# Hybrid GLA and SSD mixer, memory cross-attention and gated feed-forward layer

A Trainium2 kernel in Tile, and a series of changes to it. Each change is traced through the code, then its result is given.

The kernel walks the sequence in blocks of 512 tokens through three phases: a mixer with gated linear attention and SSD chunks that writes `mixT`, a cross-attention over memory (`x_mix`, `x_scores`, `x_values`), and a gated feed-forward (`fblock`). Weights and activations are split into a high and a low F32R part, and `three` forms a product of such parts with three matmuls that accumulate in PSUM. Side work is written as Python generators on the queues `side`, `back` and `nxt`, which `step` and `drain` advance between matmul groups, so those calls fix the order in which instructions are traced. Tiles come from tagged pools in PSUM and on the left and right side of SBUF, and a slot is released only after all accessors of its tile. Semaphores follow from the traced order of reads and writes, so a read traced before its producer is not held back for it.

## The inputs

The reference program's inputs, by name, type and shape:

~~~text
x_prompt: float32 [1, 2048, 1024]
x_sample: float32 [8, 4, 1024]
mem_prompt: float32 [1, 256, 1024]
state_gla: float32 [1, 8, 4, 64, 128]
state_ssm: float32 [1, 8, 8, 64, 128]
state_conv: float32 [1, 8, 3, 1024]
cache_mem_k: float32 [1, 8, 256, 4, 256]
cache_mem_v: float32 [1, 8, 256, 4, 256]
ln_mix_pre: float32 [1, 1024]
ln_mix_post: float32 [1, 1024]
w_in: float32 [1, 1024, 3096]
gla_gate_w2: float32 [1, 16, 256]
gla_gate_b: float32 [1, 256]
gla_norm_w: float32 [1, 128]
ssd_conv_w: float32 [1, 4, 1024]
ssd_conv_b: float32 [1, 1024]
ssd_dt_bias: float32 [1, 8]
ssd_A_log: float32 [1, 8]
ssd_D: float32 [1, 8]
ssd_norm_w: float32 [1, 512]
w_out: float32 [1, 1024, 1024]
ln_xa_pre: float32 [1, 1024]
ln_xa_post: float32 [1, 1024]
mem_norm_w: float32 [1, 1024]
w_xq: float32 [1, 1024, 1024]
w_xk: float32 [1, 1024, 1024]
w_xv: float32 [1, 1024, 1024]
w_xo: float32 [1, 1024, 1024]
ln_ffn_pre: float32 [1, 1024]
ln_ffn_post: float32 [1, 1024]
w_gate: float32 [1, 1024, 2816]
w_up: float32 [1, 1024, 2816]
w_down: float32 [1, 2816, 1024]
~~~

## The kernel

This version passes the check below. Parts that the changes do not touch are left out, as marked.

~~~python
from collections import deque
from contextlib import ExitStack
import numpy as np
import concourse.bass as bass
import concourse.tile as tile
from concourse import mybir
from concourse._compat import with_exitstack
from concourse.masks import make_identity
F32 = mybir.dt.float32
F32R = mybir.dt.float32r
I32 = mybir.dt.int32
AF = mybir.ActivationFunctionType
ALU = mybir.AluOpType
PSUM = bass.MemoryType.PSUM
P = 128
D = 1024
KT = D // P
BT = 512
CH = 128
NS = 32
NR = 8
FF = 2816
FT = FF // P
EPS = 1e-6
MEM = 256
AHEAD = 50
COLS = dict(gmix=KT, gxa=KT, gff=KT, gmem=KT, gate_b=2, glaw=1, convw=32, convb=8, dtb=8, alog=8, Dh=8, D=4, ssd_w=4)
def f(ap):
    return ap.bitcast(F32)
@with_exitstack
def hymba_kernel(ctx: ExitStack, tc: tile.TileContext, a: dict, o: dict, dbg: dict | None = None):
# ... lines 32 to 34 left out
    NB = seq // BT
    NCH = BT // CH
    const = ctx.enter_context(tc.tile_pool(name="const", bufs=1))
    sctx = ctx.enter_context(ExitStack())
    samp = sctx.enter_context(tc.tile_pool(name="samp", bufs=1, side="right"))
    wp = ctx.enter_context(tc.tile_pool(name="wp", bufs=2))
    small = ctx.enter_context(tc.tile_pool(name="small", bufs=4))
    acc = ctx.enter_context(tc.tile_pool(name="acc", bufs=4, space=PSUM))
    mx = ctx.enter_context(tc.tile_pool(name="mx", bufs=4, space=PSUM))
    def mxt():
        return mx.tile([P, 512], F32, name="mx")
    def acct():
        return acc.tile([P, 512], F32, name="acc")
    side, back = deque(), deque()
    def step(q):
        while q:
            try:
                next(q[0])
                return
            except StopIteration:
                q.popleft()
    def drain(q):
        while q:
            step(q)
    mixT = tc.dram_tile([P, 8, seq], F32, name="mixT")
    def cload(name, shape, src, eng=None):
        t = const.tile(shape, F32, name=name)
        (eng or nc.scalar).dma_start(out=t, in_=src)
        return t
    ident = const.tile([P, P], F32, name="ident")
    make_identity(nc, ident)
    ones = const.tile([P, P], F32, name="ones")
    nc.vector.memset(ones, 1.0)
    onesr = const.tile([P, P], F32R, name="onesr")
    nc.vector.memset(f(onesr), 1.0)
    epst = const.tile([P, 1], F32, name="epst")
    nc.vector.memset(epst, EPS)
    nhalf = const.tile([P, 8], F32, name="nhalf")
# ... lines 73 to 82 left out
    def wload(src, pieces=1, pool=None):
        raw = wp.tile([P, 1024], F32, name="wraw", bufs=3)
        nc.sync.dma_start(out=raw, in_=src)
        hi = (pool or wp).tile([P, 1024], F32R, name="whi")
        lo = (pool or wp).tile([P, 1024], F32R, name="wlo")
        w = 1024 // pieces
        with tc.high_priority(offset=AHEAD):
            for c in range(pieces):
                cs = slice(c * w, (c + 1) * w)
                last[0] = nc.scalar.activation(hi[:, cs], raw[:, cs], AF.Copy)
                nc.vector.tensor_tensor(lo[:, cs], raw[:, cs], f(hi)[:, cs], op=ALU.subtract)
        return raw, hi, lo
    def three(ps, wh, wl, ah, al, start, stop):
        nc.tensor.matmul(ps, lhsT=wh, rhs=ah, start=start, stop=False)
        nc.tensor.matmul(ps, lhsT=wh, rhs=al, start=False, stop=False)
        nc.tensor.matmul(ps, lhsT=wl, rhs=ah, start=False, stop=stop)
    def rstd_of(ss, n, width, rows=P, cols=1):
        ms = small.tile([P, 8], F32, name="ms")
        nc.vector.tensor_scalar(ms[:rows, :cols], ss, 1.0 / width, EPS, op0=ALU.mult, op1=ALU.add)
        rs = small.tile([P, 8], F32, name=n)
        nc.gpsimd.tensor_tensor(out=rs[:rows, :cols], in0=ms[:rows, :cols], in1=nhalf[:rows, :cols], op=ALU.pow)
        return rs
    def fold(dst, ps):
        nc.vector.tensor_copy(dst, ps[0:32])
        for g in range(1, 4):
            nc.vector.tensor_tensor(dst, ps[32 * g:32 * g + 32], dst, op=ALU.add)
    def softplus(out, ps, pl, rows, n):
        w = 8 * n
        x = pl.tile([P, 32], F32, name="spx")[:rows, :w]
        nc.vector.tensor_tensor(x.rearrange("p (c h) -> p c h", h=8), ps.rearrange("p (c h) -> p c h", h=8),
                                dtb[:rows].unsqueeze(1).broadcast_to([rows, n, 8]), op=ALU.add)
        e = pl.tile([P, 32], F32, name="spe")[:rows, :w]
        nc.scalar.activation(e, x, AF.Abs)
        nc.scalar.activation(e, e, AF.Exp, scale=-1.0)
        s = pl.tile([P, 32], F32, name="sps")[:rows, :w]
# ... lines 118 to 121 left out
        p = pl.tile([P, 32], F32, name="spp")[:rows, :w]
# ... lines 123 to 135 left out
    s_xbc = samp.tile([P, 8, NR, 7], F32, name="s_xbc")
    s_z = samp.tile([P, 4, NS], F32, name="s_z")
    s_g = samp.tile([P, 4, NS], F32, name="s_g")
    s_q = samp.tile([P, 2, NS], F32, name="s_q")
    s_k = samp.tile([P, 2, NS], F32, name="s_k")
    s_sp = samp.tile([40, NS], F32, name="s_sp")
    s_v = samp.tile([NS, 512], F32, name="s_v")
    lctx = ExitStack()
    pa1 = lctx.enter_context(tc.tile_pool(name="pa1", bufs=1, reuse_waits="tile"))
    lpool = {}
    def left_pool(name):
        lpool[name] = lctx.enter_context(tc.tile_pool(name=name, bufs=1, reuse_waits="tile"))
    actx = ExitStack()
    def right_pool(name):
        return actx.enter_context(tc.tile_pool(name=name, bufs=1, side="right", reuse_waits="tile"))
    pstate = right_pool("pstate")
    pa = right_pool("pa")
    late = {}
    def silu(*tiles):
        for t in tiles:
            tc.keep_in_program_order(nc.scalar.activation(t, t, AF.Silu))
        tc.keep_in_program_order(nc.scalar.preload_act_table_set("natural_log_exp_and_others"))
    xst, rbs = {}, {}
    nxt = deque()
    def tokens(b):
        has_s = b == 0
        T = BT + (NS if has_s else 0)
        rcol = None
        if has_s:
            rb = pa1.tile([P, T], F32, name="rb")
            xt = pa1.tile([P, D], F32, name="xt")
            nc.scalar.dma_start(out=xt[:NS], in_=a["xs"])
            sss = small.tile([P, 8], F32, name="ss")
            nc.scalar.activation(xt[:NS], xt[:NS], AF.Square, accum_out=sss[:NS, 0:1])
            rss = rstd_of(sss[:NS, 0:1], "rs", D, rows=NS)
            dg = pa1.tile([P, P], F32, name="dg", bufs=2)
            nc.vector.tensor_scalar(dg[:NS, :NS], ident[:NS, :NS], rss[:NS, 0:1], None, op0=ALU.mult)
            ps = mxt()
            nc.tensor.matmul(ps[:, :NS], lhsT=ones[:NS], rhs=dg[:NS, :NS], start=True, stop=True)
            nc.scalar.copy(rb[:, BT:T], ps[:, :NS])
            rcol = pa1.tile([P, 8], F32, name="rcol")
            nc.vector.tensor_copy(rcol[:NS, 4:5], rss[:NS, 0:1])
        ss = small.tile([P, 8], F32, name="ss")
        if has_s:
            xts = pa.tile([P, 4, D], F32, name="xc")
        for i in range(4):
            if has_s:
                xt = xts[:, i]
            else:
                xt = pa1.tile([P, D], F32, name="xt")
            (nc.sync if has_s else nc.scalar).dma_start(out=xt, in_=a["x"][b * BT + i * P:b * BT + (i + 1) * P, :])
            if not has_s:
                yield
            nc.scalar.activation(xt, xt, AF.Square, accum_out=ss[:, i:i + 1])
        if not has_s:
            rb = pa1.tile([P, T], F32, name="rb")
            xrs[b] = [xload(b, kt) for kt in range(6)]
        rs = rstd_of(ss[:, 0:4], "rs", D, cols=4)
        if has_s:
            nc.vector.tensor_copy(rcol[:, 0:4], rs[:, 0:4])
        ps = mxt()
        for i in range(4):
            dg = pa1.tile([P, P], F32, name="dg", bufs=2)
            nc.vector.tensor_scalar(dg, ident, rs[:, i:i + 1], None, op0=ALU.mult)
            nc.tensor.matmul(ps[:, i * P:(i + 1) * P], lhsT=ones, rhs=dg, start=True, stop=True)
        nc.scalar.copy(rb[:, 0:BT], ps)
        rbs[b] = rb, rcol
        yield
    xrs = {}
    def xload(b, kt):
        t = pa1.tile([P, BT], F32, name="xr", bufs=6)
        nc.scalar.dma_start(out=t, in_=a["xT"][kt * P:(kt + 1) * P, b * BT:(b + 1) * BT])
        return t
    def activations(b):
        has_s = b == 0
        T = BT + (NS if has_s else 0)
        xh, xl = [], []
        sx = None
        if has_s:
            sx = pa1.tile([P, 8, NS], F32, name="sx")
            nc.gpsimd.dma_start(out=sx, in_=a["xsT"].rearrange("(k p) t -> p k t", p=P))
            nc.gpsimd.tensor_tensor(out=sx, in0=sx, in1=gmix.unsqueeze(2).broadcast_to([P, KT, NS]), op=ALU.mult)
        raws = {}
        if has_s:
            for c in range(4):
                t = pa.tile([P, 4, BT], F32, name=("z", "bd")[c // 2]) if c % 2 == 0 else t
                v = t[:, 2 * (c % 2):2 * (c % 2) + 2]
                nc.sync.dma_start(out=v, in_=a["xT"][2 * c * P:2 * (c + 1) * P, 0:BT].rearrange("(k p) t -> p k t", p=P))
                raws[2 * c], raws[2 * c + 1] = v[:, 0], v[:, 1]
        for kt in range(KT):
            h = pa1.tile([P, T], F32R, name=f"xh{kt}")
            l = pa1.tile([P, T], F32R, name=f"xl{kt}")
            if has_s:
                xr, g = raws[kt], gmix[:, kt:kt + 1]
                nc.scalar.activation(h[:, 0:BT], xr, AF.Copy, scale=g)
                nc.vector.scalar_tensor_tensor(l[:, 0:BT], xr, g, f(h)[:, 0:BT], op0=ALU.mult, op1=ALU.subtract)
                nc.scalar.activation(h[:, BT:T], sx[:, kt], AF.Copy)
                nc.vector.tensor_tensor(l[:, BT:T], sx[:, kt], f(h)[:, BT:T], op=ALU.subtract)
            else:
                xr = xrs[b][kt] if kt < 6 else xload(b, kt)
                nc.vector.scalar_tensor_tensor(xr, xr, gmix[:, kt:kt + 1], rbs[b][0], op0=ALU.mult, op1=ALU.mult)
                nc.scalar.activation(h, xr, AF.Copy)
                nc.vector.tensor_tensor(l, xr, f(h), op=ALU.subtract)
            xh.append(h)
            xl.append(l)
        xst[b] = xh, xl, sx
    nc.scalar.preload_act_table_set("natural_log_exp_and_others")
    w_first = [wload(a["w_in_fm"][0], 4)]
    activations(0)
    w_first.insert(0, wload(a["w_in_fm"][1], 2))
    for _ in tokens(0):
        pass
    w2 = cload("w2", [16, 256], a["gla_gate_w2"])
    ahead = const.tile([P, 8], F32, name="ahead")
    nc.scalar.activation(ahead, alog, AF.Exp)
    nc.vector.tensor_scalar(ahead, ahead, -1.0, None, op0=ALU.mult)
    triu = const.tile([P, P], F32, name="triu")
    nc.gpsimd.affine_select(out=triu, in_=ones, pattern=[[1, P]], compare_op=ALU.is_ge, fill=0.0, base=0, channel_multiplier=-1)
    maski = const.tile([P, P], I32, name="maski")
    nc.vector.tensor_copy(maski, triu)
    carry = pstate.tile([P, 8, 3], F32, name="carry")
    nc.vector.memset(carry, 0.0)
    Sg = pstate.tile([P, 2, P], F32, name="Sg")
    nc.vector.memset(Sg, 0.0)
    Ss = pstate.tile([P, 512], F32, name="Ss")
    nc.vector.memset(Ss, 0.0)
    bmask = pstate.tile([16, 8], F32, name="bmask")
    nc.vector.tensor_tensor(bmask, ident[:16, 0:8], ident[:16, 8:16], op=ALU.add)
    rmask = pstate.tile([P, BT], F32, name="rmask")
# ... lines 265 to 270 left out
    def memory():
      with ExitStack() as mctx:
        pm = mctx.enter_context(tc.tile_pool(name="pm", bufs=1, side="right"))
        def mt_(shape, name, dt=F32, bufs=1):
            return pm.tile(shape, dt, name=name, bufs=bufs)
# ... lines 276 to 278 left out
        def load(q):
            r = mt_([P, 2, MEM], "memr", bufs=2)
            nc.scalar.dma_start(out=r, in_=a["memT"][q * 2 * P:(q + 1) * 2 * P].rearrange("(k p) m -> p k m", p=P))
            raws.append(r)
        def parts(q):
            r = raws[q]
            for k in range(2):
# ... lines 286 to 324 left out
    def folds():
        pa2 = late["pa2"]
        def fold_qk(n, h, Kh, Kl):
# ... lines 328 to 334 left out
            for u in range(2):
                t = pa2.tile([P, 512], F32, name="fold", bufs=2)
# ... lines 337 to 339 left out
        def fold_vo(n, h, Vh, Vl):
# ... lines 341 to 346 left out
            for mt in range(2):
                t = pa2.tile([P, 512], F32, name="fold", bufs=2)
                nc.scalar.copy(t, pss[mt])
                nc.gpsimd.dma_start(out=wvo[n, h][:, mt], in_=t)
        for which, (out, fold_) in enumerate(((o["mk"], fold_qk), (o["mv"], fold_vo))):
            for h in range(4):
                us = slice(2 * h, 2 * h + 2)
                raw = pa2.tile([P, 2, MEM], F32, name="fraw")
                nc.gpsimd.dma_start(out=raw, in_=kv[which, us].rearrange("u p m -> p u m"))
                nc.gpsimd.dma_start(out=out[2 * h * P:2 * (h + 1) * P].rearrange("(u p) m -> p u m", p=P), in_=raw)
                hi, lo = (pa2.tile([P, 2, MEM], F32R, name=n) for n in ("fh", "fl"))
# ... lines 358 to 363 left out
    def block(b):
        has_s = b == 0
        T = BT + (NS if has_s else 0)
        segs = [(0, 272), (272, 544)] if has_s else [(0, 512)]
        xh, xl, sx = xst.pop(b)
        rb, rcol = rbs.pop(b)
        def beside(folds=True):
            step(side)
            step(nxt)
            if folds or "pa2" not in late:
                step(back)
        def pieces(pss):
            if has_s:
                return [(pss[0][:, 0:272], 0, 272, False), (pss[1][:, 0:240], 272, 512, False), (pss[1][:, 240:272], 0, 32, True)]
            return [(pss[0], 0, 512, False)]
        def fm(u):
            _, wh, wl = w_first.pop() if w_first else wload(a["w_in_fm"][u])
            pss = [mxt() if has_s and u == 2 else acct() for _ in segs]
            for kt in range(KT):
# ... lines 383 to 389 left out
        def fm_narrow(u):
            raw = wp.tile([P, 1024], F32, name="wraw", bufs=3)
            nc.sync.dma_start(out=raw, in_=a["w_in_fm"][u])
            both = wp.tile([P, 1024], F32R, name="whi")
# ... lines 394 to 402 left out
            return pieces(pss)
        def keep(dst, pp, lo, hi, of_s):
            if has_s:
                r = rb[:, BT:T] if of_s else rb[:, lo:hi]
# ... lines 407 to 411 left out
        xc_ = pa.tile([P, 8, BT], F32, name="xc")
        xc = [xc_[:, i] for i in range(8)]
        for i in range(8):
            pre = pa.tile([P, 3 + BT], F32, name="pre", bufs=2)
# ... lines 416 to 425 left out
        sp = pa.tile([40, BT], F32, name="sp")
# ... lines 427 to 435 left out
        dt = pa.tile([P, 32], F32, name="dt")
        lcl = pa.tile([P, 64], F32, name="lcl")
        lc, ll = lcl[:, 0:32], lcl[:, 32:64]
        wl_ = pa.tile([P, 96], F32, name="wl_")
        wdec, ell, elc = (wl_[:, 32 * i:32 * i + 32] for i in range(3))
        lcT = pa.tile([16, BT], F32, name="lcT")
        def decays():
# ... lines 443 to 446 left out
            dA = pa.tile([P, 32], F32, name="dA")
# ... lines 448 to 458 left out
            hl = pa.tile([P, NCH, 16], F32R, name="hl")
# ... lines 460 to 468 left out
        em = pa.tile([P, 2, NCH], F32, name="em")
        el = pa.tile([P, 2, NCH], F32, name="el")
        ebl = pa.tile([P, 2, NCH], F32, name="ebl")
        bb = pa.tile([P, 4, BT], F32, name="bd")
        dd = [(bb[:, j], bb[:, 2 + j]) for j in range(2)]
        def gates():
# ... lines 475 to 479 left out
            logsig(bb[:, 0:2], pss, pa.tile([P, 2, BT], F32, name="R"), BT)
# ... lines 481 to 494 left out
        side.appendleft(gates())
        def tm(n):
            ps = [acct() for i in range(4)]
            psv = mxt() if has_s else None
            for u in range(4):
                wr, wh, wl = wload(a["w_in_tm"][n, u])
                for i in range(4):
                    for kk in range(2):
                        kt = 2 * u + kk
                        three(ps[i], xh[kt][:, i * P:(i + 1) * P], xl[kt][:, i * P:(i + 1) * P],
                              wh[:, kk * 512:(kk + 1) * 512], wl[:, kk * 512:(kk + 1) * 512], kt == 0, kt == KT - 1)
                    if i % 2 == 0 and "pa2" not in late:
                        step(back)
                if has_s:
                    for kk in range(2):
                        kt = 2 * u + kk
                        g0 = (kt % 4) * 32
                        nc.tensor.matmul(psv[g0:g0 + 32], lhsT=sx[:, kt], rhs=wr[:, kk * 512:(kk + 1) * 512], start=kt < 4, stop=kt >= 4,
                                         tile_position=(0, g0))
                if u < 3:
                    beside(False)
            return ps, psv
        def s_tm(dst, psv):
            fold(dst, psv)
            nc.vector.tensor_scalar(dst, dst, rcol[:NS, 4:5], None, op0=ALU.mult)
        def s_turn(dst, psv, t):
            s_tm(t, psv)
            ps = mxt()
            for j in range(4):
                nc.tensor.transpose(ps[:, j * NS:(j + 1) * NS], t[:, j * P:(j + 1) * P], ident[:NS, :NS])
            nc.vector.tensor_copy(dst, ps[:, 0:4 * NS].rearrange("p (j t) -> p j t", t=NS))
            yield
        def silus(dst, ps):
            for i in range(4):
                tc.keep_in_program_order(nc.scalar.activation(dst[:, i], ps[i], AF.Silu, scale=rcol[:, i:i + 1] if has_s else 1.0))
        pz, psv = tm(0)
        drain(side)
        z_ = pa.tile([P, 4, 512], F32, name="z")
        silus(z_, pz)
        tc.keep_in_program_order(nc.scalar.preload_act_table_set("natural_log_exp_and_others"))
        if has_s:
            side.append(s_turn(s_z, psv, pa.tile([P, 512], F32, name="xdt")[:NS]))
            drain(back)
            late["pa2"] = right_pool("pa2")
            back.append(folds())
            for i in range(2):
                am = late["pa2"].tile([P, 4, P], F32, name=f"attm{i}")
                nc.gpsimd.memset(am, 0.0)
                late[i] = am
        beside(False)
        pa2 = late["pa2"]
        mts = {}
        def turned(first, c, y):
            ps = mxt()
            for j in range(4):
                nc.tensor.transpose(ps[:, j * P:(j + 1) * P], y[:, j * P:(j + 1) * P], ident)
            if c % 2 == 0:
                mts[first] = pa2.tile([P, 4, 2, CH], F32, name="mt", bufs=2)
            m = mts[first][:, :, c % 2]
            if first:
                for j in range(4):
                    nc.scalar.activation(m[:, j], ps[:, j * P:(j + 1) * P], AF.Copy, scale=ssdw[:, j:j + 1])
            else:
                nc.scalar.activation(m, ps.rearrange("p (j t) -> p j t", t=CH), AF.Copy, scale=glaw)
            if c % 2 == 1:
                t0 = b * BT + (c - 1) * CH
                nc.scalar.dma_start(out=mixT[:, first:first + 4, t0:t0 + 2 * CH], in_=mts[first].rearrange("p j c t -> p j (c t)"))
        v3 = lambda t: t.rearrange("p (h d) -> p h d", d=64)
        def ssd_first(c):
            cs = slice(c * CH, (c + 1) * CH)
            R = pa.tile([16, 8, CH], F32R, name="R")
            nc.gpsimd.tensor_tensor(out=R, in0=lcT[:, cs].unsqueeze(1).broadcast_to([16, 8, CH]),
                                    in1=bmask.unsqueeze(2).broadcast_to([16, 8, CH]), op=ALU.mult)
            M = pa.tile([P, 8, CH], F32, name="M")
# ... lines 569 to 571 left out
            xdt = pa.tile([P, 512], F32, name="xdt")
            nc.vector.tensor_tensor(v3(xdt), v3(px), dt[:, c * 8:(c + 1) * 8].unsqueeze(2).broadcast_to([P, 8, 64]), op=ALU.mult)
            xD = pa.tile([P, 512], F32, name="xD")
            nc.vector.tensor_tensor(v3(xD), v3(px), Dh.unsqueeze(2).broadcast_to([P, 8, 64]), op=ALU.mult)
            xw = pa.tile([P, 512], F32, name="xw")
# ... lines 577 to 580 left out
            Bt = pa.tile([P, 256], F32, name="Bt")
# ... lines 582 to 585 left out
            cbm = pa.tile([P, 2, CH], F32, name="cbm")
# ... lines 587 to 600 left out
        def ssd_second(c, M, xdt, xw, xD, Bt):
# ... lines 602 to 608 left out
            y = pa.tile([P, 512], F32, name="y")
# ... lines 610 to 619 left out
            ss = small.tile([P, 8], F32, name="ss")
            for g in range(2):
                junk = pa.tile([P, 256], F32, name="junk")
# ... lines 623 to 627 left out
        def chunks(first, second, tile0):
            t = first(0)
            yield
            y = None
            for c in range(NCH):
                if y is not None:
                    turned(tile0, c - 1, y)
                y = second(c, *t)
                if c + 1 < NCH:
                    yield
                    t = first(c + 1)
                yield
            turned(tile0, NCH - 1, y)
            yield
        side.append(chunks(ssd_first, ssd_second, 4))
        step(side)
        pg, psv = tm(1)
        gt = pa2.tile([P, 4, 512], F32, name="gt")
        silus(gt, pg)
        tc.keep_in_program_order(nc.scalar.preload_act_table_set("natural_log_exp_and_others"))
        if has_s:
            side.appendleft(s_turn(s_g, psv, pa2.tile([P, 512], F32, name="v0")[:NS]))
        beside()
        if b + 1 < NB:
            nxt.append(tokens(b + 1))
        q = pa2.tile([P, 2, BT], F32, name="q")
        k = pa2.tile([P, 2, BT], F32, name="k")
# ... lines 655 to 663 left out
        for j in range(2):
# ... lines 665 to 669 left out
            if has_s:
                nc.gpsimd.tensor_tensor(out=k[:, j], in0=k[:, j], in1=rb[:, 0:BT], op=ALU.mult)
            beside()
        v = [pa2.tile([P, 512], F32, name=f"v{i}") for i in range(4)]
        pv, psv = tm(2)
        for i in range(4):
            if has_s:
# ... lines 677 to 679 left out
        if has_s:
            s_tm(s_v, psv)
        drain(side)
        if b + 1 < NB:
            drain(nxt)
            activations(b + 1)
        def gla_first(c):
            cs = slice(c * CH, (c + 1) * CH)
            am = late[c % 2]
            pat = [mxt(), mxt()]
            for par in range(2):
                for j in range(2):
                    r0 = par * 64
                    nc.tensor.matmul(pat[par][:, j * CH:(j + 1) * CH], lhsT=k[r0:r0 + 64, j, cs], rhs=q[r0:r0 + 64, j, cs], start=True, stop=True)
            for par in range(2):
                nc.vector.copy_predicated(am[:, 2 * par:2 * par + 2], maski.unsqueeze(1).broadcast_to([P, 2, CH]),
                                          pat[par][:, 0:256].rearrange("p (j t) -> p j t", t=CH))
            pk = mxt()
            for j in range(2):
                nc.tensor.transpose(pk[:, j * P:(j + 1) * P], k[:, j, cs], ident)
            kt_ = pa2.tile([P, 256], F32, name="kt_")
            nc.scalar.copy(kt_, pk[:, 0:256])
            return am, kt_
        def gla_second(c, am, kt_):
            cs = slice(c * CH, (c + 1) * CH)
            Sp = pa2.tile([P, 2, P], F32, name="Sp")
# ... lines 706 to 724 left out
            ss = small.tile([P, 8], F32, name="ss")
            of = lambda h: po[h % 2][:, (h // 2) * P:(h // 2 + 1) * P]
            for h in range(4):
                junk = pa.tile([P, 256], F32, name="junk")
# ... lines 729 to 743 left out
    def finish_a():
        drain(side)
        nc.scalar.dma_start(out=o["conv_p"], in_=carry)
        nc.scalar.dma_start(out=o["gla_p"], in_=Sg)
        nc.scalar.dma_start(out=o["ssm_p"], in_=Ss)
        actx.close()
# ... lines 750 to 752 left out
    def sample_mixer():
      mixS, rsel, rmk = (sm2[n] for n in ("mixS", "rsel", "rmk"))
      with ExitStack() as mctx:
        pm = mctx.enter_context(tc.tile_pool(name="sm", bufs=1, side="right", reuse_waits="tile"))
        def mt_(shape, name, dt=F32, bufs=1):
            return pm.tile(shape, dt, name=name, bufs=bufs)
# ... lines 759 to 799 left out
        def sample_ssd():
# ... lines 801 to 833 left out
            R = mt_([8, 8, NS], "sR")
# ... lines 835 to 838 left out
            M = mt_([NS, 8, NS], "sM")
# ... lines 840 to 915 left out
        def sample_gla():
# ... lines 917 to 961 left out
            ss = small.tile([P, 8], F32, name="ss")
# ... lines 963 to 975 left out
            for r in range(NR):
# ... lines 977 to 983 left out
                for j in range(2):
                    nc.vector.scalar_tensor_tensor(Gr[:, j], Gr[:, j], ebl[:, j, r:r + 1], ps[:, j * P:(j + 1) * P], op0=ALU.mult, op1=ALU.add)
                nc.gpsimd.dma_start(out=o["gla_s"][r], in_=Gr)
                yield
# ... lines 988 to 990 left out
    WHOLE = ((0, (0, 1, 2, 3)), (1, (0, 1, 2, 3)))
    def proj_tm(units, ah, al, done, s_act=None, s_done=None, plan=WHOLE, mid=None, last=False):
        nu = units.shape[1]
        for k, (n, tiles) in enumerate(plan):
            pss = {i: acct() for i in tiles}
            psv = mxt() if s_act else None
            def part(i, u, wh, wl):
                for kk in range(2):
                    kt = 2 * u + kk
                    three(pss[i], ah(kt, i), al(kt, i), wh[:, kk * 512:(kk + 1) * 512], wl[:, kk * 512:(kk + 1) * 512],
                          kt == 0, kt == 2 * nu - 1)
            tail = 2 if last and k == len(plan) - 1 else 0
            for u in range(nu - tail):
                wr, wh, wl = wload(units[n, u])
                for i in tiles:
                    part(i, u, wh, wl)
                    if i % 2 == 1 or len(tiles) == 2:
                        step(side)
                step(back)
                if s_act:
                    for kk in range(2):
                        kt = 2 * u + kk
                        g0 = (kt % 4) * 32
                        nc.tensor.matmul(psv[g0:g0 + 32], lhsT=s_act(kt), rhs=wr[:, kk * 512:(kk + 1) * 512], start=kt < 4,
                                         stop=kt >= 2 * nu - 4, tile_position=(0, g0))
            ends = [(u, *wload(units[n, u])[1:]) for u in range(nu - tail, nu)]
            for i in tiles:
                for u, wh, wl in ends:
                    part(i, u, wh, wl)
                done(n, i, pss[i])
            if s_act:
                s_done(n, psv)
            if k == 0 and mid:
                mid()
    def proj_fm(unit, ah, al, has_s):
        _, wh, wl = wload(unit)
        segs = [(0, 272), (272, 544)] if has_s else [(0, 512)]
# ... lines 1028 to 1034 left out
    def norm_split(pool, parts, rows, gain, hi, lo, c0):
        hn = pool.tile([P, D], F32, name="hn")
        ss = small.tile([P, 8], F32, name="ss")
        w = D // len(parts)
        for n, p in enumerate(parts):
            nc.scalar.activation(hn[:rows, n * w:(n + 1) * w], p[:rows], AF.Square, accum_out=ss[:rows, n:n + 1])
        if len(parts) == 2:
            nc.vector.tensor_tensor(ss[:rows, 2:3], ss[:rows, 0:1], ss[:rows, 1:2], op=ALU.add)
        rs = rstd_of(ss[:rows, 2:3] if len(parts) == 2 else ss[:rows, 0:1], "rs", D, rows=rows)
        for n, p in enumerate(parts):
            nc.vector.tensor_scalar(hn[:rows, n * w:(n + 1) * w], p[:rows], rs[:rows, 0:1], None, op0=ALU.mult)
        yield
        yield
        for n in range(2):
# ... lines 1049 to 1052 left out
            t = pool.tile([P, 512], F32, name="t512", bufs=2)
# ... lines 1054 to 1058 left out
    def keep_half(t, ps, gain, ss):
        nc.vector.tensor_tensor(t, ps, gain, op=ALU.mult)
        nc.scalar.activation(ps, ps, AF.Square, accum_out=ss)
    def residual(parts, ss, rows, xs):
        st = small.tile([P, 8], F32, name="st", bufs=2)
        nc.vector.tensor_tensor(st[:rows, 0:1], ss[:rows, 0:1], ss[:rows, 1:2], op=ALU.add)
        rs = rstd_of(st[:rows, 0:1], "rs", D, rows=rows)
        for m, x in zip(parts, xs):
            nc.vector.scalar_tensor_tensor(m[:rows], m[:rows], rs[:rows, 0:1], x[:rows], op0=ALU.mult, op1=ALU.add)
    xctx = ExitStack()
    px = None
    def post_gain(pool, name, src, n, **kw):
        t = pool.tile([P, 512], F32, name=name, **kw)
        nc.scalar.dma_start(out=t, in_=a[src][:, n * 512:(n + 1) * 512].broadcast_to([P, 512]))
        return t
    def halves(pool):
        return [pool.tile([P, 4, BT], F32R, name="a", bufs=4) for _ in range(2)]
    def split(hi, lo, raw):
        nc.scalar.activation(hi, raw, AF.Copy)
        nc.vector.tensor_tensor(lo, raw, f(hi), op=ALU.subtract)
    tok = lambda t: (lambda kt, i: t[kt // 4][:, kt % 4, i * P:(i + 1) * P])
    half = lambda t: [t[:, 0:512], t[:, 512:1024]]
    hdst = lambda b, i, n: hX[b * BT + i * P:b * BT + (i + 1) * P, n * 512:(n + 1) * 512]
    hh, pp, hk = {}, {}, {}
    def end_x():
        while side:
            step(side)
            step(back)
    def x_mix(b, mid=None):
        xm = lpool["xm"]
        ah, al = halves(xm), halves(xm)
        for kt in range(KT):
            raw = xm.tile([P, BT], F32, name="raw", bufs=2)
            nc.scalar.dma_start(out=raw, in_=mixT[:, kt, b * BT:(b + 1) * BT])
            split(ah[kt // 4][:, kt % 4], al[kt // 4][:, kt % 4], raw)
        sss = [small.tile([P, 8], F32, name="sq2", bufs=8) for _ in range(4)]
        ht = hk[b] = [[None, None] for _ in range(4)]
        ga = {}
        ga[0] = post_gain(xm, "ga0", "ln_mix_post", 0)
        def done(n, i, ps):
            if n not in ga:
                ga[n] = post_gain(px, "ga", "ln_mix_post", n, bufs=2)
            if n == 1:
                ht[i][n] = px.tile([P, 512], F32, name="h1", bufs=8)
            else:
                ht[i][n] = (px if b % 2 else xm).tile([P, 512], F32, name="h0", bufs=4)
            keep_half(ht[i][n], ps, ga[n], sss[i][:, n:n + 1])
            if n == 1:
                side.append(post(i))
        def post(i):
            if b not in hh:
                if "xh" not in lpool:
                    left_pool("xh")
                hh[b] = halves(lpool["xh"]), halves(lpool["xh"])
            x = px.tile([P, D], F32, name="x")
            nc.scalar.dma_start(out=x, in_=a["x"][b * BT + i * P:b * BT + (i + 1) * P])
            residual(ht[i], sss[i], P, half(x))
            yield from norm_split(px, ht[i], P, gxa, *hh[b], i * P)
            yield
        plan = ((0, (0, 1, 2, 3)), (1, (0, 1)), (1, (2, 3))) if b == 0 else WHOLE
        proj_tm(a["w_out"], tok(ah), tok(al), done, plan=plan, mid=mid)
    def x_scores(b):
        ph, pl = pp[b] = halves(px), halves(px)
        ah, al = hh[b]
        def softmax(n, i, ps):
            sm = small.tile([P, 8], F32, name="sm")
            nm = small.tile([P, 8], F32, name="nm")
            p = px.tile([P, 2, MEM], F32, name="p", bufs=4)
            pv = ps.rearrange("p (h m) -> p h m", m=MEM)
            nc.vector.tensor_reduce(nm[:, 0:2], pv, axis=mybir.AxisListType.X, op=ALU.max, negate=True)
            for hd in range(2):
                nc.scalar.activation(p[:, hd], pv[:, hd], AF.Exp, bias=nm[:, hd:hd + 1], accum_out=sm[:, hd:hd + 1])
            nc.vector.reciprocal(sm[:, 0:2], sm[:, 0:2])
            for hd in range(2):
                nc.vector.tensor_scalar(p[:, hd], p[:, hd], sm[:, hd:hd + 1], None, op0=ALU.mult)
            def turn():
                pt = mxt()
                for j in range(4):
                    nc.tensor.transpose(pt[:, j * P:(j + 1) * P], p[:, j // 2, (j % 2) * P:(j % 2 + 1) * P], ident)
                pv = pt.rearrange("p (k t) -> p k t", t=P)
                cs = slice(i * P, (i + 1) * P)
                nc.scalar.activation(ph[n][:, :, cs], pv, AF.Copy)
                nc.vector.tensor_tensor(pl[n][:, :, cs], pv, f(ph[n])[:, :, cs], op=ALU.subtract)
                yield
            side.append(turn())
        plan = ((0, (0, 1)), (0, (2, 3)), (1, (0, 1, 2, 3))) if b == 0 else WHOLE
        proj_tm(wqk.rearrange("n u p k c -> n u p (k c)"), tok(ah), tok(al), softmax, plan=plan, mid=(lambda: drain(side)) if b == 0 else None)
    def x_values(b):
        ph, pl = pp.pop(b)
        ht = hk.pop(b)
        sss = [small.tile([P, 8], F32, name="sq2", bufs=8) for _ in range(4)]
        at = [[None, None] for _ in range(4)]
        ga = {}
        def done(n, i, ps):
            if n not in ga:
                ga[n] = post_gain(px, "ga", "ln_xa_post", n, bufs=2)
            at[i][n] = px.tile([P, 512], F32, name=("p", "at")[n], bufs=4)
            keep_half(at[i][n], ps, ga[n], sss[i][:, n:n + 1])
            if n == 1:
                side.append(post(i))
        def post(i):
            residual(at[i], sss[i], P, ht[i])
            for m in range(2):
                nc.scalar.dma_start(out=hdst(b, i, m), in_=at[i][m])
            yield
        proj_tm(wvo.rearrange("n u p k c -> n u p (k c)"), tok(ph), tok(pl), done)
    def s_proj(units, act, out, ss, gain):
        for n in range(2):
            ps = mxt()
            for u in range(4):
                w = ps_.tile([P, 1024], F32, name="sraw", bufs=2)
                nc.sync.dma_start(out=w, in_=units[n, u])
                for kk in range(2):
                    kt = 2 * u + kk
                    g0 = (kt % 4) * 32
                    nc.tensor.matmul(ps[g0:g0 + 32], lhsT=act[:, kt], rhs=w[:, kk * 512:(kk + 1) * 512], start=kt < 4, stop=kt >= 4,
                                     tile_position=(0, g0))
                yield
            sl = slice(n * 512, (n + 1) * 512)
            fold(out[:, sl], ps)
            if ss is not None:
                j = ps_.tile([NS, 512], F32, name="sj")
                nc.scalar.activation(j, out[:, sl], AF.Square, accum_out=ss[:NS, n:n + 1])
                ga = post_gain(ps_, "ga", gain, n)
                nc.vector.tensor_tensor(out[:, sl], out[:, sl], ga[:NS], op=ALU.mult)
    def s_T(src, gain, scale):
        t = ps_.tile([P, KT, NS], F32, name="sT", bufs=2)
# ... lines 1186 to 1196 left out
    def samples():
# ... lines 1198 to 1201 left out
        with tc.tile_pool(name="ps", bufs=1, side="right", reuse_waits="tile") as ps_:
            for st in (s_mix, s_query, s_attend, s_out):
                yield from st()
    def s_mix():
        m = ps_.tile([NS, D], F32, name="s_h")
        ss = small.tile([P, 8], F32, name="s_sq", bufs=1)
        yield from s_proj(a["w_out"], sm2["mixS"], m, ss, "ln_mix_post")
        x = ps_.tile([NS, D], F32, name="s_x")
        nc.scalar.dma_start(out=x, in_=a["xs"])
        residual([m], ss, NS, [x])
        hn = ps_.tile([NS, D], F32, name="s_x")
        ss = small.tile([P, 8], F32, name="ss")
# ... lines 1214 to 1220 left out
    def s_query():
        q = ps_.tile([NS, D], F32, name="s_x")
# ... lines 1223 to 1226 left out
    def s_attend():
        q = sv["qT"]
        psc = mxt()
        for r in range(NR):
            qm = ps_.tile([P, KT, NS], F32, name="sqm", bufs=1)
            nc.vector.tensor_tensor(qm, q, sm2["rmk"][:, r].rearrange("p s t -> p (s t)").unsqueeze(1).broadcast_to([P, KT, NS]), op=ALU.mult)
            for kt in range(KT):
                hd = kt // 2
                if kt % 4 == 0:
                    kr = ps_.tile([P, 4, MEM], F32, name="sraw", bufs=2)
# ... lines 1237 to 1241 left out
        nm = small.tile([P, 8], F32, name="nm")
        sm = small.tile([P, 8], F32, name="sm")
        nc.vector.tensor_reduce(nm[:, 0:1], psc[:, 0:MEM], axis=mybir.AxisListType.X, op=ALU.max, negate=True)
        p = ps_.tile([P, MEM], F32, name="sp_", bufs=1)
# ... lines 1246 to 1252 left out
        pT = ps_.tile([P, 8, NS], F32, name="spT", bufs=1)
# ... lines 1254 to 1256 left out
        for r in range(NR):
            pm_ = ps_.tile([P, 8, NS], F32, name="sqm", bufs=1)
            nc.vector.tensor_tensor(pm_, pT, sm2["rmk"][:, r].rearrange("p s t -> p (s t)").unsqueeze(1).broadcast_to([P, 8, NS]), op=ALU.mult)
            for mt in range(2):
                vr = ps_.tile([P, D], F32, name="sraw", bufs=2)
# ... lines 1262 to 1266 left out
        ot = ps_.tile([P, MEM], F32, name="sp_", bufs=1)
# ... lines 1268 to 1272 left out
        so = ps_.tile([P, KT, NS], F32, name="sT", bufs=2)
# ... lines 1274 to 1276 left out
    def s_out():
        m = ps_.tile([NS, D], F32, name="s_x")
        ss = small.tile([P, 8], F32, name="s_sq", bufs=1)
# ... lines 1280 to 1283 left out
    SB = NB - 2
    fh = {}
    pf1 = None
    def hload(pool, b, i):
        rows = P if i < 4 else NS
        h = pool.tile([P, D], F32, name="h")
        nc.scalar.dma_start(out=h[:rows], in_=hX[b * BT + i * P:b * BT + (i + 1) * P] if i < 4 else hXs)
        return h, rows
    def f_norm(b):
        fh[b] = [[pf1.tile([P, 4, BT + NS], F32R, name="hf", bufs=4) for _ in range(2)] for _ in range(2)]
        for i in range(5 if b == SB else 4):
            if i == 4:
                drain(back)
            h, rows = hload(pf1, b, i)
            yield from norm_split(pf1, [h], rows, gff, *fh[b], i * P)
            yield
    def open_x():
        nonlocal px
        finish_a()
        px = xctx.enter_context(tc.tile_pool(name="px", bufs=1, side="right", reuse_waits="tile"))
    x_mix(0, open_x)
    for b in range(NB):
        while len(side) > (2 if b == 0 else 0):
            step(side)
        x_scores(b)
        if b < NB - 1:
            x_mix(b + 1)
        else:
            end_x()
            lctx.close()
            pf1 = ctx.enter_context(tc.tile_pool(name="pf1", bufs=1, reuse_waits="tile"))
            back.append(f_norm(0))
            step(back)
        x_values(b)
    drain(side)
    drain(back)
    xctx.close()
    samp2 = ctx.enter_context(tc.tile_pool(name="samp2", bufs=1, side="right", reuse_waits="tile"))
    sm2["mixS"] = samp2.tile([P, 8, NS], F32, name="mixS")
    sm2["rsel"] = samp2.tile([NS, NR], F32, name="rsel")
    sm2["rmk"] = samp2.tile([P, NR, NR, 4], F32, name="rmk")
    pf = ctx.enter_context(tc.tile_pool(name="pf", bufs=1, side="right", reuse_waits="tile"))
    ga_ff = pf.tile([P, D], F32, name="ga_ff")
    nc.scalar.dma_start(out=ga_ff, in_=a["ln_ffn_post"].broadcast_to([P, D]))
    back.append(samples())
    CUT = 12
    def fblock(b):
        has_s = b == SB
        final = b == NB - 1
        n_t = 5 if has_s else 4
        hh, hl = fh.pop(b)
        m = [pf.tile([P, D], F32, name="m", bufs=5) for _ in range(n_t)]
        sss = [small.tile([P, 8], F32, name="sq2", bufs=8) for _ in range(n_t)]
        hs = {}
        def finish(i):
            h, rows = (hs[i], P) if final else hload(pf, b, i)
            residual([m[i]], sss[i], rows, [h])
            nc.scalar.dma_start(out=o["y"][b * BT + i * P:b * BT + (i + 1) * P] if i < 4 else o["ys"], in_=m[i][:rows])
        def part(t0, t1):
            gh, gl = [], []
            s_f = pf.tile([P, CUT, NS], F32, name="s_f") if has_s else None
            for t in range(t1 - t0):
                if t % 4 == 0:
                    n = min(4, t1 - t0 - t)
                    gh.append(pf.tile([P, 4, BT + NS], F32R, name="a", bufs=6))
                    gl.append(pf.tile([P, 4, BT + NS], F32R, name="a", bufs=6) if n == 4 else None)
                pg = proj_fm(a["w_gate"][t0 + t], hh, hl, has_s)
                step(back)
                pu = proj_fm(a["w_up"][t0 + t], hh, hl, has_s)
                step(back)
                q = t // 4
                hi, lo = (gh[q][:, t % 4], gl[q][:, t % 4]) if gl[q] is not None else (gh[q][:, t % 4], gh[q][:, 2 + t % 4])
                for (g_, n0, n1), (u_, _, _) in zip(pg, pu):
                    s = pf1.tile([P, 512], F32, name="t512", bufs=2)[:, :n1 - n0]
                    nc.scalar.activation(s, g_, AF.Silu)
                    nc.vector.tensor_tensor(s, s, u_, op=ALU.mult)
                    nc.scalar.activation(hi[:, n0:n1], s, AF.Copy)
                    nc.vector.tensor_tensor(lo[:, n0:n1], s, f(hi[:, n0:n1]), op=ALU.subtract)
                    if n1 == BT + NS:
                        nc.gpsimd.tensor_copy(s_f[:, t], s[:, BT - n0:])
            if final and t1 == FT:
                for i in range(4):
                    t = f(pf1.tile([P, 4, BT + NS], F32R, name="hf", bufs=4)).rearrange("p k t -> p (k t)")[:, 0:D]
                    nc.scalar.dma_start(out=t, in_=hX[b * BT + i * P:b * BT + (i + 1) * P])
                    hs[i] = t
            def hip(kt, i):
                return gh[kt // 4][:, kt % 4, i * P:(i + 1) * P]
            def lop(kt, i):
                if gl[kt // 4] is None:
                    return gh[kt // 4][:, 2 + kt % 4, i * P:(i + 1) * P]
                return gl[kt // 4][:, kt % 4, i * P:(i + 1) * P]
            def done(n, i, ps):
                t = half(m[i])[n]
                if t0 == 0:
                    nc.scalar.copy(t, ps)
                    return
                nc.vector.tensor_tensor(t, ps, t, op=ALU.add)
                nc.scalar.activation(ps, t, AF.Square, accum_out=sss[i][:, n:n + 1])
                nc.vector.tensor_tensor(t, t, half(ga_ff)[n], op=ALU.mult)
                if final and n == 1:
                    finish(i)
            def s_done(n, ps):
                t = half(m[4])[n][:NS]
                if t0 == 0:
                    fold(t, ps)
                    return
                for g in range(4):
                    nc.vector.tensor_tensor(t, ps[32 * g:32 * g + 32], t, op=ALU.add)
                j = pf1.tile([P, 512], F32, name="t512", bufs=2)
                nc.scalar.activation(j[:NS], t, AF.Square, accum_out=sss[4][:NS, n:n + 1])
                nc.vector.tensor_tensor(t, t, half(ga_ff)[n][:NS], op=ALU.mult)
            proj_tm(a["w_down"][:, t0 // 2:t1 // 2], hip, lop, done, (lambda kt: s_f[:, kt]) if has_s else None, s_done,
                    last=final and t1 == FT)
        part(0, CUT)
        if not final:
            side.append(f_norm(b + 1))
        part(CUT, FT)
        drain(side)
        if not final:
            for i in range(n_t):
                finish(i)
    for b in range(NB):
        fblock(b)
def _fm(w):
    k, n = w.shape
    return np.ascontiguousarray(w.reshape(k // P, P, n // P, P).transpose(2, 1, 0, 3)).reshape(n // P, P, k)
# ... lines 1410 to 1412 left out
def _cols(g):
    return np.ascontiguousarray(g.reshape(-1, P).T)
# ... lines 1415 to 1458 left out
def kernel(**inputs):
# ... lines 1460 to 1465 left out
    for name, v in layout(inputs).items():
        arr = np.ascontiguousarray(v)
        arrays[f"in_{name}_dram"] = arr
        ins[name] = nc.dram_tensor(f"in_{name}_dram", arr.shape, mybir.dt.from_np(arr.dtype), kind="ExternalInput").ap()
    for name, shape in out_shapes(seq).items():
        outs[name] = nc.dram_tensor(f"out_{name}_dram", shape, F32, kind="ExternalOutput").ap()
# ... lines 1472 to 1477 left out
~~~

## The check

Each version is built for the chip and then run in the instruction-level simulator with its race detector on. The run must end, and the outputs must be finite and agree with the reference within bounds. A version can fail by a data race (a PSUM bank conflict among them), a semaphore race, a deadlock, NaN or inf, wrong values, a read of memory that it has not written, or a refusal by the build. The simulator fills memory that was never written with NaN and refuses most reads of bytes that still belong to an earlier tile. Tile gives a tile its slot at its first write; tiles of one tag take their slots in the order in which the code first writes them, while other ready work may be reordered; a deadlock over slots is found when the kernel is built.

## Change 1, to the kernel above

~~~diff
--- before.py
+++ after.py
@@ -989,7 +989,7 @@
         yield from sample_ssd()
         yield from sample_gla()
     WHOLE = ((0, (0, 1, 2, 3)), (1, (0, 1, 2, 3)))
-    def proj_tm(units, ah, al, done, s_act=None, s_done=None, plan=WHOLE, mid=None, last=False):
+    def proj_tm(units, ah, al, done, s_act=None, s_done=None, plan=WHOLE, mid=None, last=None, backs=1):
         nu = units.shape[1]
         for k, (n, tiles) in enumerate(plan):
             pss = {i: acct() for i in tiles}
@@ -999,21 +999,22 @@
                     kt = 2 * u + kk
                     three(pss[i], ah(kt, i), al(kt, i), wh[:, kk * 512:(kk + 1) * 512], wl[:, kk * 512:(kk + 1) * 512],
                           kt == 0, kt == 2 * nu - 1)
-            tail = 2 if last and k == len(plan) - 1 else 0
+            tail = 3 if last and k == len(plan) - 1 else 0
             for u in range(nu - tail):
                 wr, wh, wl = wload(units[n, u])
                 for i in tiles:
                     part(i, u, wh, wl)
                     if i % 2 == 1 or len(tiles) == 2:
                         step(side)
-                step(back)
+                for _ in range(backs):
+                    step(back)
                 if s_act:
                     for kk in range(2):
                         kt = 2 * u + kk
                         g0 = (kt % 4) * 32
                         nc.tensor.matmul(psv[g0:g0 + 32], lhsT=s_act(kt), rhs=wr[:, kk * 512:(kk + 1) * 512], start=kt < 4,
                                          stop=kt >= 2 * nu - 4, tile_position=(0, g0))
-            ends = [(u, *wload(units[n, u])[1:]) for u in range(nu - tail, nu)]
+            ends = [(u, *wload(units[n, u], pool=last if u == nu - tail else None)[1:]) for u in range(nu - tail, nu)]
             for i in tiles:
                 for u, wh, wl in ends:
                     part(i, u, wh, wl)
@@ -1059,12 +1060,12 @@
     def keep_half(t, ps, gain, ss):
         nc.vector.tensor_tensor(t, ps, gain, op=ALU.mult)
         nc.scalar.activation(ps, ps, AF.Square, accum_out=ss)
-    def residual(parts, ss, rows, xs):
+    def residual(parts, ss, rows, xs, of=None):
         st = small.tile([P, 8], F32, name="st", bufs=2)
         nc.vector.tensor_tensor(st[:rows, 0:1], ss[:rows, 0:1], ss[:rows, 1:2], op=ALU.add)
         rs = rstd_of(st[:rows, 0:1], "rs", D, rows=rows)
-        for m, x in zip(parts, xs):
-            nc.vector.scalar_tensor_tensor(m[:rows], m[:rows], rs[:rows, 0:1], x[:rows], op0=ALU.mult, op1=ALU.add)
+        for m, x, s in zip(parts, xs, of or parts):
+            nc.vector.scalar_tensor_tensor(m[:rows], s[:rows], rs[:rows, 0:1], x[:rows], op0=ALU.mult, op1=ALU.add)
     xctx = ExitStack()
     px = None
     def post_gain(pool, name, src, n, **kw):
@@ -1084,13 +1085,21 @@
         while side:
             step(side)
             step(back)
+    mixed = {}
+    def x_load(b):
+        xm = lpool["xm"]
+        ah, al = mixed[b] = halves(xm), halves(xm)
+        raws = []
+        for kt in range(KT + 1):
+            if kt < KT:
+                raws.append(xm.tile([P, BT], F32, name="raw", bufs=2))
+                nc.scalar.dma_start(out=raws[kt], in_=mixT[:, kt, b * BT:(b + 1) * BT])
+            if kt:
+                split(ah[(kt - 1) // 4][:, (kt - 1) % 4], al[(kt - 1) // 4][:, (kt - 1) % 4], raws[kt - 1])
+                yield
     def x_mix(b, mid=None):
         xm = lpool["xm"]
-        ah, al = halves(xm), halves(xm)
-        for kt in range(KT):
-            raw = xm.tile([P, BT], F32, name="raw", bufs=2)
-            nc.scalar.dma_start(out=raw, in_=mixT[:, kt, b * BT:(b + 1) * BT])
-            split(ah[kt // 4][:, kt % 4], al[kt // 4][:, kt % 4], raw)
+        ah, al = mixed.pop(b)
         sss = [small.tile([P, 8], F32, name="sq2", bufs=8) for _ in range(4)]
         ht = hk[b] = [[None, None] for _ in range(4)]
         ga = {}
@@ -1161,7 +1170,7 @@
             for m in range(2):
                 nc.scalar.dma_start(out=hdst(b, i, m), in_=at[i][m])
             yield
-        proj_tm(wvo.rearrange("n u p k c -> n u p (k c)"), tok(ph), tok(pl), done)
+        proj_tm(wvo.rearrange("n u p k c -> n u p (k c)"), tok(ph), tok(pl), done, backs=2 if b == NB - 1 else 1)
     def s_proj(units, act, out, ss, gain):
         for n in range(2):
             ps = mxt()
@@ -1301,11 +1310,16 @@
         nonlocal px
         finish_a()
         px = xctx.enter_context(tc.tile_pool(name="px", bufs=1, side="right", reuse_waits="tile"))
+    for _ in x_load(0):
+        pass
     x_mix(0, open_x)
     for b in range(NB):
         while len(side) > (2 if b == 0 else 0):
             step(side)
+        if b < NB - 1:
+            back.append(x_load(b + 1))
         x_scores(b)
+        drain(back)
         if b < NB - 1:
             x_mix(b + 1)
         else:
@@ -1336,7 +1350,7 @@
         sss = [small.tile([P, 8], F32, name="sq2", bufs=8) for _ in range(n_t)]
         hs = {}
         def finish(i):
-            h, rows = (hs[i], P) if final else hload(pf, b, i)
+            h, rows = hload(pf, b, i)
             residual([m[i]], sss[i], rows, [h])
             nc.scalar.dma_start(out=o["y"][b * BT + i * P:b * BT + (i + 1) * P] if i < 4 else o["ys"], in_=m[i][:rows])
         def part(t0, t1):
@@ -1393,7 +1407,7 @@
                 nc.scalar.activation(j[:NS], t, AF.Square, accum_out=sss[4][:NS, n:n + 1])
                 nc.vector.tensor_tensor(t, t, half(ga_ff)[n][:NS], op=ALU.mult)
             proj_tm(a["w_down"][:, t0 // 2:t1 // 2], hip, lop, done, (lambda kt: s_f[:, kt]) if has_s else None, s_done,
-                    last=final and t1 == FT)
+                    last=ctx.enter_context(tc.tile_pool(name="pe", bufs=1, side="right", reuse_waits="tile")) if final and t1 == FT else None)
         part(0, CUT)
         if not final:
             side.append(f_norm(b + 1))
~~~

The change prefetches mixT through x_load on back, holds three final w_down units with one in a new pool pe, steps back twice in the last x_values, and has the final finish use hload. Two things are to be checked: whether pe opens with room and no later right-side pool still open, and whether x_load(b + 1) fills mixed before x_mix(b + 1) reads it.

`samples()` goes on `back` after `pf` is open, and holds `ps` in a `with` block on the right side; `sample_mixer` holds `sm` likewise. `f_norm(SB)` calls `drain(back)` at `i == 4`, and `drain(side)` in the preceding `fblock` runs `f_norm(SB)` to its end. Both pools are therefore closed when `fblock(NB - 1)` opens `pe` above `pf`. `pe` holds one `whi` and one `wlo`, 2 × 4096 bytes per partition. `ps` stood there beside the same `pf` and `pf1` with two `sraw` buffers of 4096 bytes and more tags, so the room exists. The other two tail units fill the two `wp` slots.

`x_load(b + 1)` enters `mixed` on its first step and splits eight `raw` tiles before it ends. It joins `back` before `x_scores(b)`, and the `drain(back)` after that call exhausts it; a plain `for` exhausts `x_load(0)`. Its four `a` tiles take the four slots that the matmuls of `x_mix(b)`, traced earlier, read last. With `bufs=2`, `raws[kt + 1]` follows the split of `raws[kt - 1]`. `x_mix(b + 1)` pops filled tiles.

Verdict: it passes the check.

Result: the version passed the check.

## Change 2, on top of change 1

~~~diff
--- before.py
+++ after.py
@@ -999,22 +999,21 @@
                     kt = 2 * u + kk
                     three(pss[i], ah(kt, i), al(kt, i), wh[:, kk * 512:(kk + 1) * 512], wl[:, kk * 512:(kk + 1) * 512],
                           kt == 0, kt == 2 * nu - 1)
-            tail = 3 if last and k == len(plan) - 1 else 0
+            tail = 2 if last and k == len(plan) - 1 else 0
             for u in range(nu - tail):
                 wr, wh, wl = wload(units[n, u])
                 for i in tiles:
                     part(i, u, wh, wl)
                     if i % 2 == 1 or len(tiles) == 2:
                         step(side)
-                for _ in range(backs):
-                    step(back)
+                step(back)
                 if s_act:
                     for kk in range(2):
                         kt = 2 * u + kk
                         g0 = (kt % 4) * 32
                         nc.tensor.matmul(psv[g0:g0 + 32], lhsT=s_act(kt), rhs=wr[:, kk * 512:(kk + 1) * 512], start=kt < 4,
                                          stop=kt >= 2 * nu - 4, tile_position=(0, g0))
-            ends = [(u, *wload(units[n, u], pool=last if u == nu - tail else None)[1:]) for u in range(nu - tail, nu)]
+            ends = [(u, *wload(units[n, u])[1:]) for u in range(nu - tail, nu)]
             for i in tiles:
                 for u, wh, wl in ends:
                     part(i, u, wh, wl)
@@ -1407,7 +1406,7 @@
                 nc.scalar.activation(j[:NS], t, AF.Square, accum_out=sss[4][:NS, n:n + 1])
                 nc.vector.tensor_tensor(t, t, half(ga_ff)[n][:NS], op=ALU.mult)
             proj_tm(a["w_down"][:, t0 // 2:t1 // 2], hip, lop, done, (lambda kt: s_f[:, kt]) if has_s else None, s_done,
-                    last=ctx.enter_context(tc.tile_pool(name="pe", bufs=1, side="right", reuse_waits="tile")) if final and t1 == FT else None)
+                    last=final and t1 == FT)
         part(0, CUT)
         if not final:
             side.append(f_norm(b + 1))
~~~

The change returns the final w_down tail to two units from wp, drops the pool pe, and steps back once per unit whatever backs says. Two things are to be checked: whether both tail units' whi and wlo fit in the two slots of each tag until their last matmul, and whether f_norm(0) has filled fh[0] before fblock(0) reads it.

The second part of the final block covers tiles `CUT` to `FT`, 12 to 22, so `nu` is 5 and, in the last pass, `nu - tail` is 3. Units 0, 1 and 2 run in the loop, and every `part` that reads them is traced before `ends` is built. `whi` and `wlo` come from `wp` with two slots each: unit 3 takes the slots of unit 1, and unit 4 those of unit 2. No `wload` stands between `ends` and the last `part`, and `done` and `finish` call none, so both units stay in place. `last` is now a plain truth value, and it is only tested as one.

`back.append(f_norm(0))` comes in the last trip over `b`. `x_values` then steps `back` once for each of four units in two passes, eight times. What those steps leave over is run by `drain(back)`, which loops until the queue is empty and stands before `fblock(0)`. The rows of `hX` that `f_norm(0)` loads come from the posts of `x_values(0)`, which the `while len(side)` loop of the next trip exhausts. `fh.pop(0)` thus gets tiles whose first 512 columns, the ones that block 0 reads, are all written.

Verdict: it passes the check.

Result: the version passed the check.

## Change 3, to the kernel above

~~~diff
--- before.py
+++ after.py
@@ -1004,7 +1004,7 @@
                 wr, wh, wl = wload(units[n, u])
                 for i in tiles:
                     part(i, u, wh, wl)
-                    if i % 2 == 1 or len(tiles) == 2:
+                    if i % 2 == 1:
                         step(side)
                 step(back)
                 if s_act:
@@ -1142,7 +1142,7 @@
                 yield
             side.append(turn())
         plan = ((0, (0, 1)), (0, (2, 3)), (1, (0, 1, 2, 3))) if b == 0 else WHOLE
-        proj_tm(wqk.rearrange("n u p k c -> n u p (k c)"), tok(ah), tok(al), softmax, plan=plan, mid=(lambda: drain(side)) if b == 0 else None)
+        proj_tm(wqk.rearrange("n u p k c -> n u p (k c)"), tok(ah), tok(al), softmax, plan=plan)
     def x_values(b):
         ph, pl = pp.pop(b)
         ht = hk.pop(b)
~~~

The change steps side only after odd-numbered tiles in proj_tm, including two-tile passes, and drops the drain of side after the first pass of x_scores(0). Two things are to be checked: whether post(2) and post(3) have written their columns of hh[0] before the pass over tiles (2, 3) reads them, and whether each turn is issued before its p slot is taken again.

After `x_mix(0)` the loop `while len(side) > (2 if b == 0 else 0):` stops with `post(2)` and `post(3)` queued. The `step` that pops `post(1)` runs on into `post(2)`, so `post(2)` is at its first yield and `post(3)` has not begun. `norm_split` yields twice before its column loop, with nothing written to `hi` or `lo` until then, and `post` adds a yield. In the first pass of `x_scores(0)` only `i == 1` steps `side`, once in each of four units. The most those steps reach is `post(2)` at its second and third yields, then `post(3)` at its first and second.

No drain follows. In the second pass `part(2, 0)` brings no step, and `part(3, 0)` reads columns 384:512 of the `a` tiles of `hh[0]`. `post(3)` writes them later in the code, so its writes are ordered behind this read. Until then the bytes are an earlier tile's, and the simulator refuses the read.

Of the four `p` slots two are taken by then. The fifth `p` is written only in the third pass, past this point.

Verdict: it reads memory that it has not written, or goes out of bounds.

Result: the version read memory that it had not written, or went out of bounds.

~~~text
RuntimeError: Attempt to read data for sbuf tensor a_8447 (id: 1203) accessed memory that's potentially conflicting with
  - xr_6393 (line 206, id: 911)
~~~

## Change 4, on top of change 1

~~~diff
--- before.py
+++ after.py
@@ -989,7 +989,7 @@
         yield from sample_ssd()
         yield from sample_gla()
     WHOLE = ((0, (0, 1, 2, 3)), (1, (0, 1, 2, 3)))
-    def proj_tm(units, ah, al, done, s_act=None, s_done=None, plan=WHOLE, mid=None, last=None, backs=1):
+    def proj_tm(units, ah, al, done, s_act=None, s_done=None, plan=WHOLE, mid=None, last=False, backs=1):
         nu = units.shape[1]
         for k, (n, tiles) in enumerate(plan):
             pss = {i: acct() for i in tiles}
@@ -1060,12 +1060,12 @@
     def keep_half(t, ps, gain, ss):
         nc.vector.tensor_tensor(t, ps, gain, op=ALU.mult)
         nc.scalar.activation(ps, ps, AF.Square, accum_out=ss)
-    def residual(parts, ss, rows, xs, of=None):
+    def residual(parts, ss, rows, xs):
         st = small.tile([P, 8], F32, name="st", bufs=2)
         nc.vector.tensor_tensor(st[:rows, 0:1], ss[:rows, 0:1], ss[:rows, 1:2], op=ALU.add)
         rs = rstd_of(st[:rows, 0:1], "rs", D, rows=rows)
-        for m, x, s in zip(parts, xs, of or parts):
-            nc.vector.scalar_tensor_tensor(m[:rows], s[:rows], rs[:rows, 0:1], x[:rows], op0=ALU.mult, op1=ALU.add)
+        for m, x in zip(parts, xs):
+            nc.vector.scalar_tensor_tensor(m[:rows], m[:rows], rs[:rows, 0:1], x[:rows], op0=ALU.mult, op1=ALU.add)
     xctx = ExitStack()
     px = None
     def post_gain(pool, name, src, n, **kw):
@@ -1350,7 +1350,7 @@
         sss = [small.tile([P, 8], F32, name="sq2", bufs=8) for _ in range(n_t)]
         hs = {}
         def finish(i):
-            h, rows = hload(pf, b, i)
+            h, rows = (hs[i], P) if final else hload(pf, b, i)
             residual([m[i]], sss[i], rows, [h])
             nc.scalar.dma_start(out=o["y"][b * BT + i * P:b * BT + (i + 1) * P] if i < 4 else o["ys"], in_=m[i][:rows])
         def part(t0, t1):
~~~

The change makes the final block's finish read the residual from the preloaded hs tiles instead of calling hload, removes the of argument of residual, and defaults last to False. Two things are to be checked: whether the hs loads enter the hf slots only after proj_fm's last reads of hh and hl, and whether each hs[i] keeps its hX rows until finish(i) reads them.

Tag `hf` in `pf1` has `bufs=4`, and `fh[b]` takes four tiles: two for `hh`, two for `hl`. In the final block the `hs` loads stand under `if final and t1 == FT:`, after the loop over `t` that makes every `proj_fm` call, and `part(0, CUT)` skips them. The readers of `hh` and `hl` are thus traced first, and each DMA into an `hf` slot waits for the release that depends on them.

The four `hs` tiles fill the four slots exactly, and `side.append(f_norm(b + 1))` is under `if not final`, so no later tile claims one. Each view takes `D` = 1024 of the 4 × 544 = 2176 elements in a row of its tile. The `hX` rows come from the posts of `x_values(NB - 1)`, exhausted by `drain(side)` before the first `fblock`. `finish(i)` runs in `done` for `n == 1` with `t0` = 12, reads `hs[i]` as `x` in `residual`, and is ordered after the DMA. The block is not `SB`, so `i` stays within 0 to 3. A call that leaves `last` at its default `False` has a tail of 0 and an empty `ends`, as with `None`; the final call still passes the pool `pe`.

Verdict: it passes the check.

Result: the version passed the check.
